# A change to a kernel

A Trainium2 kernel in Tile. Each change is traced through the code before it is run; then its result is given, and at the end why.

## The inputs

From the reference program:

~~~python
D_MODEL = 1024
BATCH = 1
SEQ = 512
DEPTH = 2
HEAD_DIM = 64
ATT_HEADS = 6
CONV_GROUPS = 4
RWKV_HEADS = 6
ATT_W = ATT_HEADS * HEAD_DIM
CONV_W = CONV_GROUPS * HEAD_DIM
RWKV_W = RWKV_HEADS * HEAD_DIM
D_MIX = ATT_W + CONV_W + RWKV_W
DIFF_HALF = HEAD_DIM // 2
CONV_K = 3
DECAY_LORA = 64
ICLR_LORA = 64
GATE_LORA = 128
RWKV_SPLITS = (RWKV_W, RWKV_W, RWKV_W, DECAY_LORA, ICLR_LORA, GATE_LORA)
RWKV_COLS = 3 * RWKV_W + DECAY_LORA + ICLR_LORA + GATE_LORA
N_IN = 3 * ATT_W + 3 * CONV_W + RWKV_COLS
D_FF = 4 * D_MODEL
Q_BLOCK = 128
NORM_EPS = 1e-6
GN_EPS = 64e-5
kernel_name = 'hymba_diffattn_shortconv_rwkv7'
_drawn_inputs = setup_inputs
def setup_inputs(seed: int = 0) -> dict:
    key = jax.random.key(seed)
    ks = iter(jax.random.split(key, 32))
    f32 = jnp.float32
    nrm = lambda shape, scale: jax.random.normal(next(ks), shape, f32) * scale
    uni = lambda shape: jax.random.uniform(next(ks), shape, f32)
    L = DEPTH
    return {
        'x': nrm((BATCH, SEQ, D_MODEL), 1.0),
        'norm_mix_g': 1.0 + nrm((L, D_MODEL), 0.02),
        'w_in': nrm((L, D_MODEL, N_IN), D_MODEL ** -0.5),
        'lam_q1': nrm((L, DIFF_HALF), 0.1),
        'lam_k1': nrm((L, DIFF_HALF), 0.1),
        'lam_q2': nrm((L, DIFF_HALF), 0.1),
        'lam_k2': nrm((L, DIFF_HALF), 0.1),
        'subln_g': 1.0 + nrm((L, HEAD_DIM), 0.02),
        'conv_w': nrm((L, CONV_K, CONV_W), CONV_K ** -0.5),
        'shift_mu': uni((L, RWKV_COLS)),
        'rwkv_w0': -6.0 + 5.0 * uni((L, RWKV_W)),
        'rwkv_w_up': nrm((L, DECAY_LORA, RWKV_W), 0.1 * DECAY_LORA ** -0.5),
        'rwkv_a0': nrm((L, RWKV_W), 0.1),
        'rwkv_a_up': nrm((L, ICLR_LORA, RWKV_W), 0.5 * ICLR_LORA ** -0.5),
        'rwkv_g_up': nrm((L, GATE_LORA, RWKV_W), GATE_LORA ** -0.5),
        'rwkv_k_k': 0.85 + nrm((L, RWKV_W), 0.02),
        'rwkv_k_a': 1.0 + nrm((L, RWKV_W), 0.02),
        'rwkv_r_k': nrm((L, RWKV_HEADS, HEAD_DIM), 0.1),
        'lnx_g': 1.0 + nrm((L, RWKV_W), 0.02),
        'lnx_b': nrm((L, RWKV_W), 0.02),
        'w_out': nrm((L, D_MIX, D_MODEL), D_MIX ** -0.5),
        'norm_mlp_g': 1.0 + nrm((L, D_MODEL), 0.02),
        'w_mlp_up': nrm((L, D_MODEL, D_FF), D_MODEL ** -0.5),
        'w_mlp_down': nrm((L, D_FF, D_MODEL), D_FF ** -0.5),
        'final_norm_g': 1.0 + nrm((D_MODEL,), 0.02),
    }
def setup_inputs(seed=0):
    import zlib
    import numpy as np
    out = dict(_drawn_inputs(seed))
    spreads = {}
    factors = {'lam_q1': 4.0,
     'subln_g': 4.887,
     'rwkv_w_up': 8.0,
     'rwkv_a0': 3.852,
     'rwkv_k_k': 5.642,
     'rwkv_k_a': 6.025,
     'lnx_g': 8.0,
     'lnx_b': 7.828,
     'final_norm_g': 2.87}
    for name, (base, spread) in spreads.items():
        noise = np.random.default_rng([zlib.crc32(name.encode()), seed]).standard_normal(out[name].shape)
        drawn = base * np.exp(spread * noise) if base else spread * noise
        out[name] = __import__('jax').numpy.asarray(drawn.astype(out[name].dtype))
    for name, factor in factors.items():
        out[name] = (out[name] * factor).astype(out[name].dtype)
    return out
~~~

## The kernel

This version passes the check below. Parts that the changes do not touch are left out, as marked.

~~~python
import math
from contextlib import ExitStack
import numpy as np
import concourse.bass as bass
import concourse.tile as tile
from concourse import mybir
from concourse._compat import with_exitstack
F32 = mybir.dt.float32
F32R = mybir.dt.float32r
BF16 = mybir.dt.bfloat16
I32 = mybir.dt.int32
AF = mybir.ActivationFunctionType
ALU = mybir.AluOpType
AX = mybir.AxisListType
PSUM = bass.MemoryType.PSUM
L = 2
D = 1024
S = 512
P = 128
NK = D // P
NB = S // P
C = 64
NCH = S // C
HD = 64
ATT_H = 6
EPS = 1e-6
GN_EPS = 64e-5
NG_IN = 26
# ... lines 29 to 40 stand in the diff
    c = np.zeros((P, N_CST), np.float32)
    i = np.arange(P)
    same = (i[:, None] // C) == (i[None, :] // C)
    c[:, K_ID:K_ID + P] = np.eye(P)
    c[:, K_TRI:K_TRI + P] = np.where(same & (i[:, None] <= i[None, :]), -math.exp(-0.5), 0.0)
    c[:, K_CENT:K_CENT + P] = np.eye(P) - np.where(same, 1.0 / HD, 0.0)
    c[:, K_BONE:K_BONE + P] = same
    s = (i % C)[:, None]
# ... lines 49 to 58 stand in the diff
    return c
@with_exitstack
def tile_trunk(ctx: ExitStack, tc: tile.TileContext, xT, wts, prm_d, cst_d, lora_d, gup_d, lam_d, fin_d, out):
    nc = tc.nc
    act, dve, pool, pe = nc.scalar, nc.vector, nc.gpsimd, nc.tensor
# ... lines 64 to 69 stand in the diff
    xv = xT.rearrange("(j p) s -> j p s", p=P)
    for j in range(NK):
        nc.sync.dma_start(x[j], xv[j])
    prm = [cp.tile([P, N_PRM], F32, tag=f"prm{l}", name=f"prm{l}") for l in range(L)]
    for l in range(L):
        nc.scalar.dma_start(prm[l], prm_d[l])
    cst = cp.tile([P, N_CST], F32, tag="cst", name="cst")
    nc.scalar.dma_start(cst, cst_d)
    fin = cp.tile([P, NK], F32, tag="fin", name="fin")
    nc.scalar.dma_start(fin, fin_d)
    lamr = cp.tile([P, L, 2, 2, 32], F32, tag="lamr", name="lamr")
    nc.scalar.dma_start(lamr.rearrange("p a b c d -> p (a b c d)"),
                        lam_d.unsqueeze(0).to_broadcast([P, L * 128]))
    ident = cst[:, K_ID:K_ID + P]
    tri = cst[:, K_TRI:K_TRI + P]
    cent = cst[:, K_CENT:K_CENT + P]
    bone = cst[:, K_BONE:K_BONE + P]
    gmask = cst[:, K_GM:K_GM + P]
    bo2 = cst[:, K_BO2:K_BO2 + 2]
    ones1 = cp.tile([P, 1], F32, tag="ones1", name="ones1")
# ... lines 90 to 92 left out
    causb = cp.tile([P, P], BF16, tag="causb", name="causb")
    dve.tensor_copy(causb, cst[:, K_CAUS:K_CAUS + P])
    drv = []
    for l in range(L):
        d = cp.tile([P, 16], F32, tag=f"drv{l}", name=f"drv{l}")
        dve.tensor_scalar(d[:, 0:11], prm[l][:, C_MU:C_MU + 11], -1.0, 1.0, ALU.mult, ALU.add)
        dve.tensor_scalar(d[:, 11:14], prm[l][:, C_KA:C_KA + 3], -1.0, 1.0, ALU.mult, ALU.add)
        li = 0.8 - 0.6 * math.exp(-0.3 * l)
        dve.tensor_scalar(d[:, 14:15], prm[l][:, C_SUB:C_SUB + 1], 1.0 - li, None, ALU.mult)
        drv.append(d)
    lpr = cp.tile([P, L, 2, 32], F32, tag="lpr", name="lpr")
    dve.tensor_tensor(lpr, lamr[:, :, :, 0, :], lamr[:, :, :, 1, :], ALU.mult)
    lsum = cp.tile([P, L, 2], F32, tag="lsum", name="lsum")
    dve.tensor_reduce(lsum, lpr, AX.X, ALU.add)
    lexp = cp.tile([P, L, 2], F32, tag="lexp", name="lexp")
    nlam = cp.tile([P, L], F32, tag="nlam", name="nlam")
    def lam_exp():
        act.activation(lexp.rearrange("p a b -> p (a b)"), lsum.rearrange("p a b -> p (a b)"), AF.Exp)
        for l in range(L):
# ... lines 112 to 133 stand in the diff
        if mx is None:
            dve.tensor_scalar(xx, xin, mul, add, ALU.mult, ALU.add)
        else:
            dve.tensor_scalar(xx, xin, mx, None, ALU.max)
        dve.tensor_scalar(t.bitcast(I32), xx.bitcast(I32), 1, None, ALU.logical_shift_right)
        dve.tensor_scalar(y.bitcast(I32), t.bitcast(I32), -1, 0x5F3759DF, ALU.mult, ALU.add)
        for _ in range(3):
            dve.tensor_tensor(t, y, y, ALU.mult)
            dve.scalar_tensor_tensor(t, t, -0.5, xx, ALU.mult, ALU.mult)
            dve.scalar_tensor_tensor(y, t, 1.5, y, ALU.add, ALU.mult)
    def act_split(hi, lo, src):
        act.copy(hi, src)
        dve.tensor_tensor(lo, src, hi.bitcast(F32), ALU.subtract)
    nrm = {}
    def norm_tile(j, key):
        sq = wp.tile([P, S], F32, tag="sq", bufs=2, name=f"sq{key}_{j}")
        act.activation(sq, x[j], AF.Square)
        if j == 0:
            acc = wp.tile([P, S], F32, tag="acc", bufs=1, name=f"acc{key}")
            nrm[key] = acc
            pool.tensor_copy(acc, sq)
        else:
# ... lines 156 to 169 stand in the diff
        act.copy(rs, rb)
        return rs
    def scaled(j, gcol, key):
        hi = cp.tile([P, S], F32R, tag=f"ahi{j}", name=f"ahi{key}_{j}")
        lo = cp.tile([P, S], F32R, tag=f"alo{j}", name=f"alo{key}_{j}")
# ... lines 175 to 192 stand in the diff
    acts = [scaled(j, prm[0][:, C_GMIX + j:C_GMIX + j + 1], "m0") for j in range(NK)]
    for l in range(L):
        pr = prm[l]
        dr = drv[l]
        wbase = l * NG
# ... lines 198 to 204 stand in the diff
            rs = None
            def proj(g, name):
                nonlocal rs
                pt = psum("mm", 2, f"pj{l}_{g}")
                mm3(pt, weights(wbase + g), acts)
# ... lines 210 to 217 stand in the diff
                dve.memset(p[:, 0:1], 0.0)
                dve.tensor_tensor(p[:, 1:], pt, rs, ALU.mult)
                d = tmp(f"d{name}")
# ... lines 221 to 238 stand in the diff
                av.append(a)
            zg = shifted(25, 10, tmp("zg"), "g")
            sgd = mp.tile([P, S], F32, tag="sgd", name=f"sgd{l}")
# ... lines 242 to 244 left out
            mixed = [None] * NK
            def mix_out(j, src):
                hi = cp.tile([P, S], F32R, tag=f"ahi{j}", name=f"mhi{l}_{j}")
                lo = cp.tile([P, S], F32R, tag=f"alo{j}", name=f"mlo{l}_{j}")
                act_split(hi, lo, src)
                mixed[j] = (hi, lo)
            def rwkv_pair(t):
                n = f"{l}_{t}"
                zk = shifted(18 + t, 3 + t, tmp(f"zk{t}"), f"k{t}")
                zr = shifted(15 + t, 0 + t, tmp(f"zr{t}"), f"r{t}")
                zvp = mp.tile([P, C + S], F32, tag="zv", bufs=1, name=f"zv{n}")
                dve.memset(zvp[:, :C], 0.0)
                zv = shifted(21 + t, 6 + t, zvp[:, C:], f"v{t}")
# ... lines 258 to 276 stand in the diff
                act.activation(t1, a, AF.Identity, scale=pr[:, C_KA + t:C_KA + t + 1], bias=dr[:, 11 + t:12 + t])
                k2 = tmp(f"k2{t}")
                pool.tensor_tensor(k2, zk, t1, ALU.mult)
                bb = tmp(f"bb{t}")
# ... lines 281 to 443 stand in the diff
                q = mp.tile([P, S], F32, tag="q", bufs=1, name=f"q{n}")
                dve.scalar_tensor_tensor(q, pq, 32 ** -0.5, rs, ALU.mult, ALU.mult)
                pk = proj(3 + t, f"kk{t}")
# ... lines 447 to 469 stand in the diff
                            dve.tensor_reduce(mxx, sc[:, :nk], AX.X, ALU.max, negate=True)
                            p_ = mp.tile([P, S], F32, tag="pp", bufs=3, name=f"pp{n}_{h}_{b}_{e}")
                            act.activation(p_[:, :nk], sc[:, :nk], AF.Exp, bias=mxx, accum_out=sm[:, e:e + 1])
                            pp.append(p_)
                        dve.reciprocal(sm[:, 2:4], sm[:, 0:2])
                        dve.tensor_tensor(sm[:, 3:4], sm[:, 3:4], nlam[:, l:l + 1], ALU.mult)
# ... lines 476 to 507 stand in the diff
            fp = mx.enter_context(tc.tile_pool(name=f"fp{l}", bufs=1))
            RING = 10
            mids = {}
            rs2 = None
            def up(i):
                pt = psum("mm", 2, f"up{l}_{i}")
                mm3(pt, weights(wbase + NG_IN + NG_OUT + i), acts)
                r = fp.tile([P, S], F32, tag="r", bufs=2, name=f"r{l}_{i}")
                act.activation(r, pt, AF.Relu)
                m = fp.tile([P, S], F32, tag="m", bufs=2, name=f"m{l}_{i}")
                dve.tensor_tensor(m, pt, r, ALU.mult)
                hi = fp.tile([P, S], F32R, tag="mh", bufs=RING, name=f"mh{l}_{i}")
                lo = fp.tile([P, S], F32R, tag="ml", bufs=RING, name=f"ml{l}_{i}")
                act.copy(hi, m)
                pool.tensor_tensor(lo, m, hi.bitcast(F32), ALU.subtract)
                mids[i] = (hi, lo)
            done = 0
            for g in range(4):
                while done < min(32, 8 * g + RING):
                    up(done)
                    done += 1
                    if rs2 is None:
                        rs2 = norm_stat(key, square=True)
                for j in range(NK):
                    pt = psum("mm", 2, f"dn{l}_{g}_{j}")
                    mm3(pt, weights(wbase + NG_IN + NG_OUT + NG_UP + 8 * g + j), [mids[8 * g + k] for k in range(8)])
                    dd = fp.tile([P, S], F32, tag="dd", bufs=3, name=f"dd{l}_{g}_{j}")
                    dve.tensor_tensor(dd, pt, rs2, ALU.mult)
                    (dve if g == 3 else pool).tensor_tensor(x[j], x[j], dd, ALU.add)
                    if g == 3:
                        norm_tile(j, f"m{l + 1}")
        if l + 1 < L:
            acts = [scaled(j, prm[l + 1][:, C_GMIX + j:C_GMIX + j + 1], f"m{l + 1}") for j in range(NK)]
# ... lines 541 to 547 stand in the diff
    return np.ascontiguousarray(v.reshape(-1, P).T)
def _layout(inputs):
    a = {k: np.asarray(v) for k, v in inputs.items()}
    xT = np.ascontiguousarray(a["x"].reshape(S, D).T)
    def groups(w):
        k, n = w.shape
        return w.reshape(k // P, P, n // P, P).transpose(2, 1, 0, 3)
    w = np.empty((L * NG, P, NK, P), np.float32)
    for l in range(L):
# ... lines 557 to 563 stand in the diff
        for g in range(4):
            w[b + 8 * g:b + 8 * g + 8] = groups(a["w_mlp_down"][l][g * D:(g + 1) * D])
    prm = np.zeros((L, P, N_PRM), np.float32)
    lora = np.zeros((L, P, 2, 384), np.float32)
    for l in range(L):
# ... lines 569 to 574 left out
        for c, name in ((C_A0, "rwkv_a0"), (C_KK, "rwkv_k_k"), (C_KA, "rwkv_k_a"), (C_LG, "lnx_g"), (C_LB, "lnx_b")):
# ... lines 576 to 582 left out
    return {
        "xT": xT,
        "wts": w.reshape(L * NG, P, NK * P),
        "prm": prm,
        "cst": _constants(),
# ... lines 588 to 591 left out
    }
def kernel(**inputs):
# ... lines 594 to 600 stand in the diff
        tile_trunk(tc, *args)
    r = _run(nc, [arrays], core_ids=[0])
    got = r.results[0]["outT"]
    return np.ascontiguousarray(got.T).reshape(1, S, D)
~~~

## The check

Each version is built for the chip and then run in the instruction-level simulator with its race detector on. The run must end, and the outputs must be finite and agree with the reference within bounds. A version can fail by a data race, a semaphore race, a deadlock, NaN or inf, wrong values, a read of memory that it has not written, or a refusal by the build. The simulator fills memory that was never written with NaN and refuses most reads of bytes that still belong to an earlier tile. Tile gives a tile its slot at its first write; tiles of one tag take their slots in the order in which the code first writes them, while other ready work may be reordered; a deadlock over slots is found when the kernel is built. The race detector takes semaphore waits and drains, with what follows from them, as order. Queue order serves between TensorE's matmuls and transposes, except in the row-tile case below; on another engine it does not order a compute instruction's write after an earlier compute instruction's read, whatever the distance. It also counts as data races, when nothing orders them, two engines on one PSUM bank and 32-partition quadrant, reads included; two matmuls from different row tiles of one tiling mode into one bank and quadrant; and two Pool instructions in which different Q7 cores both read or both write the same 16 partitions, the cores being counted from each operand's start partition. A wait on an engine's compute instruction covers its earlier compute instructions. Most reads of SBUF or PSUM bytes last written under another tensor's name are refused, padding included.

## Change 1, to the kernel above

~~~diff
--- before.py
+++ after.py
@@ -29,12 +29,17 @@
 NG_OUT = 8
 NG_UP = 32
 NG_DN = 32
+K_ORD = (0, 5, 3, 1, 6, 4, 2, 7)
+K_EARLY = 6
+INV_LAG = 0
+ORDER = "R0 A0 C0 R0 R1 A0 R0 A1 C1 R1 R2 A1 R1 A2 O0 O2 R2 A2 O4 O6 R2"
 NG = NG_IN + NG_OUT + NG_UP + NG_DN
 C_GMIX, C_GMLP, C_SUB, C_CONV, C_MU = 0, 8, 16, 17, 23
 C_A0, C_KK, C_KA, C_RK, C_LG, C_LB = 34, 37, 40, 43, 46, 49
 N_PRM = 52
 K_ID, K_TRI, K_CENT, K_BONE, K_GM, K_LV = 0, 128, 256, 384, 512, 640
-K_CAUS = K_LV + 6 * C
+K_M16 = K_LV + C
+K_CAUS = K_M16 + C
 K_BO2 = K_CAUS + 128
 N_CST = K_BO2 + 2
 def _constants():
@@ -49,10 +54,9 @@
     t = np.arange(C)[None, :]
     c[:, K_GM:K_GM + C] = s < t
     c[:, K_GM + C:K_GM + 2 * C] = s <= t
-    for n in range(6):
-        m = 1 << n
-        c[:, K_LV + n * C:K_LV + (n + 1) * C] = (
-            (s // (2 * m) == t // (2 * m)) & ((s // m) % 2 == 0) & ((t // m) % 2 == 1))
+    m = 16
+    c[:, K_LV:K_LV + C] = (s // (2 * m) == t // (2 * m)) & ((s // m) % 2 == 0) & ((t // m) % 2 == 1)
+    c[:, K_M16:K_M16 + C] = s // m == t // m
     c[:, K_CAUS:K_CAUS + P] = np.where(i[None, :] <= i[:, None], 0.0, -3.0e38)
     c[:, K_BO2] = i < C
     c[:, K_BO2 + 1] = i >= C
@@ -64,6 +68,7 @@
     cp = ctx.enter_context(tc.tile_pool(name="cp", bufs=1))
     wp = ctx.enter_context(tc.tile_pool(name="wp", bufs=2))
     ps = ctx.enter_context(tc.tile_pool(name="ps", bufs=2, space=PSUM))
+    dp = ctx.enter_context(tc.tile_pool(name="dp", bufs=2, space=bass.MemoryType.DRAM))
     def psum(tag, bufs, name):
         return ps.tile([P, 512], F32, tag=tag, bufs=bufs, name=name)
     x = [cp.tile([P, S], F32, tag=f"x{j}", name=f"x{j}") for j in range(NK)]
@@ -112,22 +117,26 @@
             li = 0.8 - 0.6 * math.exp(-0.3 * l)
             dve.tensor_tensor(nlam[:, l:l + 1], lexp[:, l, 1:2], lexp[:, l, 0:1], ALU.subtract)
             dve.tensor_scalar(nlam[:, l:l + 1], nlam[:, l:l + 1], 1.0, -li, ALU.mult, ALU.add)
+    WB = 3
     def weights(g, k0=0, k1=NK):
-        n = k1 - k0
-        raw = wp.tile([P, NK, P], F32, tag="raw", bufs=2, name=f"raw{g}_{k0}")
-        nc.sync.dma_start(raw[:, :n].rearrange("p k c -> p (k c)"), wts[g, :, k0 * P:k1 * P])
-        hi = wp.tile([P, NK, P], F32R, tag="whi", bufs=2, name=f"whi{g}_{k0}")
-        lo = wp.tile([P, NK, P], F32R, tag="wlo", bufs=2, name=f"wlo{g}_{k0}")
-        act.copy(hi[:, :n], raw[:, :n])
-        dve.tensor_tensor(lo[:, :n], raw[:, :n], hi[:, :n].bitcast(F32), ALU.subtract)
-        return hi, lo
-    def mm3(out_ps, w, acts, k0=0):
-        hi, lo = w
+        for a in range(k0, k1, 4):
+            n = min(4, k1 - a)
+            raw = wp.tile([P, 4, P], F32, tag="raw", bufs=WB, name=f"raw{g}_{a}")
+            nc.sync.dma_start(raw[:, :n].rearrange("p k c -> p (k c)"), wts[g, :, a * P:(a + n) * P])
+            hi = wp.tile([P, 4, P], F32R, tag="whi", bufs=WB, name=f"whi{g}_{a}")
+            lo = wp.tile([P, 4, P], F32R, tag="wlo", bufs=WB, name=f"wlo{g}_{a}")
+            act.copy(hi[:, :n], raw[:, :n])
+            dve.tensor_tensor(lo[:, :n], raw[:, :n], hi[:, :n].bitcast(F32), ALU.subtract)
+            for k in range(n):
+                yield hi[:, k], lo[:, k]
+    last_mm = []
+    def mm3(out_ps, w, acts):
         n = len(acts)
-        for k, (ahi, alo) in enumerate(acts):
-            pe.matmul(out_ps, hi[:, k], ahi, start=(k == 0), stop=False)
-            pe.matmul(out_ps, hi[:, k], alo, start=False, stop=False)
-            pe.matmul(out_ps, lo[:, k], ahi, start=False, stop=(k == n - 1))
+        for k, ((whi, wlo), (ahi, alo)) in enumerate(zip(w, acts)):
+            pe.matmul(out_ps, whi, ahi, start=(k == 0), stop=False)
+            pe.matmul(out_ps, whi, alo, start=False, stop=False)
+            ins = pe.matmul(out_ps, wlo, ahi, start=False, stop=(k == n - 1))
+            last_mm.append(ins.ins)
     def rsqrt(y, xin, n, mul, add, mx=None):
         xx = cp.tile([P, 24], F32, tag="rsx", bufs=2, name="rsx")[:, :n]
         t = cp.tile([P, 24], F32, tag="rst", bufs=2, name="rst")[:, :n]
@@ -156,14 +165,14 @@
             pool.tensor_tensor(nrm[key], nrm[key], sq, ALU.add)
     def norm_stat(key, square=False):
         acc = nrm[key]
-        pt = psum("sm", 4, f"pss{key}")
+        pt = psum("rp", 2, f"pss{key}")
         for b in range(NB):
             pe.matmul(pt[:, b:b + 1], acc[:, b * P:(b + 1) * P], ones1, start=True, stop=True)
         r = cp.tile([P, NB], F32, tag="rr", bufs=2, name=f"rr{key}")
         rsqrt(r, pt[:, :NB], NB, 1.0 / D, EPS)
         if square:
             dve.tensor_tensor(r, r, r, ALU.mult)
-        rb = psum("sm", 4, f"prb{key}")
+        rb = psum("rp", 2, f"prb{key}")
         for b in range(NB):
             pe.matmul(rb[:, b * P:(b + 1) * P], r[:, b:b + 1].to_broadcast([P, P]), ident, start=True, stop=True)
         rs = cp.tile([P, S], F32, tag="rs", bufs=1, name=f"rs{key}")
@@ -175,18 +184,17 @@
         act.activation(hi, x[j], AF.Identity, scale=gcol)
         dve.scalar_tensor_tensor(lo, x[j], gcol, hi.bitcast(F32), ALU.mult, ALU.subtract)
         return hi, lo
-    def head_stat(prod, key):
-        pt = psum("sm", 4, f"phs{key}")
+    def head_stat(prod, key, tag, bufs):
+        pt = psum(tag, bufs, f"phs{key}")
         for b in range(NB):
             pe.matmul(pt[:, 2 * b:2 * b + 2], prod[:, b * P:(b + 1) * P], bo2, start=True, stop=True)
         return pt[:, :2 * NB]
-    def head_bcast(r, key):
-        rb = psum("sm", 4, f"phb{key}")
-        rw = cp.tile([P, 2 * NB, HD], F32, tag="rw", bufs=1, name=f"rw{key}")
-        pool.tensor_copy(rw, r.unsqueeze(2).to_broadcast([P, 2 * NB, HD]))
+    def head_bcast(r, key, tag, bufs):
+        rb = psum(tag, bufs, f"phb{key}")
+        rw = cp.tile([P, 2 * NB, HD], F32, tag="rw", bufs=2, name=f"rw{key}")
+        act.copy(rw, r.unsqueeze(2).to_broadcast([P, 2 * NB, HD]))
         for b in range(NB):
-            pe.matmul(rb[:, b * P:(b + 1) * P], rw[:, 2 * b:2 * b + 2].rearrange("p h f -> p (h f)"),
-                      ident, start=True, stop=True)
+            pe.transpose(rb[:, b * P:(b + 1) * P], rw[:, 2 * b:2 * b + 2].rearrange("p h f -> p (h f)"), ident)
         return rb
     for j in range(NK):
         norm_tile(j, "m0")
@@ -198,7 +206,7 @@
         key = f"m{l}"
         with ExitStack() as mx:
             mp = mx.enter_context(tc.tile_pool(name=f"mp{l}", bufs=1))
-            lor = mp.tile([P, 2, 384], F32, tag="lor", name=f"lor{l}")
+            lor = mp.tile([P, 2, 384], F32, tag="pT", bufs=1, name=f"lor{l}")
             nc.scalar.dma_start(lor, lora_d[l])
             gup = mp.tile([P, 384], F32, tag="gup", name=f"gup{l}")
             nc.scalar.dma_start(gup, gup_d[l])
@@ -210,8 +218,8 @@
                 if rs is None:
                     rs = norm_stat(key)
                 return pt
-            def tmp(name, bufs=8):
-                return mp.tile([P, S], F32, tag="tmp", bufs=bufs, name=f"{name}_{l}")
+            def tmp(name, tag="tp", bufs=7):
+                return mp.tile([P, S], F32, tag=tag, bufs=bufs, name=f"{name}_{l}")
             def shifted(g, n, out, name):
                 pt = proj(g, name)
                 p = mp.tile([P, S + 1], F32, tag="pe1", bufs=2, name=f"p{name}_{l}")
@@ -221,18 +229,18 @@
                 act.activation(d, p[:, 1:], AF.Identity, scale=dr[:, n:n + 1])
                 dve.scalar_tensor_tensor(out, p[:, :S], pr[:, C_MU + n:C_MU + n + 1], d, ALU.mult, ALU.add)
                 return out
-            zwa = shifted(24, 9, mp.tile([P, S], F32, tag="zwa", name=f"zwa{l}"), "wa")
-            th = mp.tile([C + 1, S], F32, tag="th", name=f"th{l}")
+            zwa = shifted(24, 9, tmp("zwa"), "wa")
+            th = tmp("th")
             act.activation(th[:C], zwa[:C], AF.Tanh)
             dve.memset(th[C:C + 1], 1.0)
             sg = mp.tile([P, NB, 384], F32, tag="sg", name=f"sg{l}")
             for b in range(NB):
-                pw = psum("sm", 4, f"pw{l}_{b}")
-                pe.matmul(pw[:, :384], th[:, b * P:(b + 1) * P], lor[:C + 1, 0], start=True, stop=True)
+                pw = psum("rp", 2, f"pw{l}_{b}")
+                pe.matmul(pw[:, :384], th[:C + 1, b * P:(b + 1) * P], lor[:C + 1, 0], start=True, stop=True)
                 act.activation(sg[:, b], pw[:, :384], AF.Sigmoid)
             av = []
             for t in range(3):
-                pa = psum("sm", 4, f"pa{l}_{t}")
+                pa = psum("rp", 2, f"pa{l}_{t}")
                 pe.matmul(pa, lor[C:, 1, t * P:(t + 1) * P], zwa[C:], start=True, stop=True)
                 a = mp.tile([P, S], F32, tag="av", bufs=3, name=f"av{l}_{t}")
                 act.activation(a, pa, AF.Sigmoid, bias=pr[:, C_A0 + t:C_A0 + t + 1])
@@ -258,19 +266,21 @@
                 a = av[t]
                 dx = mp.tile([P, NCH, C + 1], F32, tag="dx", name=f"dx{n}")
                 di = tmp(f"di{t}")
-                pl = psum("sm", 4, f"pl{n}")
+                pl = psum("rp", 2, f"pl{n}")
                 for b in range(NB):
                     pe.matmul(pl[:, b * P:(b + 1) * P], sg[:, b, t * P:(t + 1) * P], tri, start=True, stop=True)
                 dve.memset(dx[:, :, 0:1], 1.0)
                 act.activation(dx[:, :, 1:], pl.rearrange("p (c s) -> p c s", s=C), AF.Exp)
                 act.activation(di, pl, AF.Exp, scale=-1.0)
+                dc = mp.tile([P, NCH], F32, tag="dc", bufs=2, name=f"dc{n}")
+                pool.tensor_copy(dc, dx[:, :, C])
                 sq = tmp(f"ksq{t}")
                 kcol = pr[:, C_KK + t:C_KK + t + 1]
                 act.activation(sq, zk, AF.Square, scale=kcol)
-                st = head_stat(sq, f"k{n}")
-                rk = cp.tile([P, 2 * NB], F32, tag="rh", bufs=2, name=f"rk{n}")
+                st = head_stat(sq, f"k{n}", "rp", 2)
+                rk = cp.tile([P, 2 * NB], F32, tag="rk", bufs=2, name=f"rk{n}")
                 rsqrt(rk, st, 2 * NB, 1.0, 0.0, mx=1e-24)
-                rb = head_bcast(rk, f"k{n}")
+                rb = head_bcast(rk, f"k{n}", "rp", 2)
                 kkn = tmp(f"kkn{t}")
                 dve.scalar_tensor_tensor(kkn, zk, kcol, rb, ALU.mult, ALU.mult)
                 t1 = tmp(f"t1{t}")
@@ -281,163 +291,202 @@
                 pool.tensor_tensor(bb, kkn, a, ALU.mult)
                 pd = tmp(f"pd{t}")
                 dve.scalar_tensor_tensor(pd, zr, pr[:, C_RK + t:C_RK + t + 1], k2, ALU.mult, ALU.mult)
-                pb = psum("sm", 4, f"pb{n}")
+                pb = psum("rp", 2, f"pb{n}")
                 pe.matmul(pb, bone, pd, start=True, stop=True)
-                bon = mp.tile([P, S], F32, tag="bon", bufs=1, name=f"bon{n}")
+                bon = mp.tile([P, S], F32, tag="bon", bufs=2, name=f"bon{n}")
                 dve.tensor_tensor(bon, pb, zv, ALU.mult)
-                ar = mp.tile([P, NCH, 2, C], F32, tag="ar", bufs=1, name=f"ar{n}")
                 c3 = lambda ap: ap.rearrange("p (c s) -> p c s", s=C)
-                dve.scalar_tensor_tensor(ar[:, :, 0], c3(kkn), -1.0, dx[:, :, :C], ALU.mult, ALU.mult)
-                pool.tensor_tensor(ar[:, :, 1], c3(zr), dx[:, :, 1:], ALU.mult)
+                wk = mp.tile([P, NCH, 2, 3, C], F32, tag="wk", bufs=2, name=f"wk{n}")
                 bk = mp.tile([P, NCH, 2, C], F32, tag="bk", bufs=1, name=f"bk{n}")
                 for h in range(2):
                     r = slice(h * C, (h + 1) * C)
-                    dve.tensor_tensor(bk[r, :, h], c3(k2)[r], c3(di)[r], ALU.mult)
-                    pool.tensor_tensor(bk[r, :, 1 - h], c3(bb)[r], c3(di)[r], ALU.mult)
-                vs = mp.tile([P, NCH, 2, HD], F32, tag="vs", bufs=1, name=f"vs{n}")
-                pv = psum("sm", 4, f"pv{n}")
-                pv2 = psum("sm", 4, f"pw2{n}")
-                pv3 = psum("sm", 4, f"pw3{n}")
+                    dve.scalar_tensor_tensor(wk[r, :, h, 0], c3(kkn)[r], -1.0, dx[r, :, :C], ALU.mult, ALU.mult)
+                    pool.tensor_tensor(wk[r, :, h, 2], c3(zr)[r], dx[r, :, 1:], ALU.mult)
+                    pool.tensor_tensor(bk[r, :, h], c3(bb)[r], c3(di)[r], ALU.mult)
+                    dve.tensor_tensor(bk[r, :, 1 - h], c3(k2)[r], c3(di)[r], ALU.mult)
+                vs = mp.tile([P, NCH, 2, HD], F32, tag="vs", bufs=2, name=f"vs{n}")
+                pv = psum("rp", 2, f"pv{n}")
+                pv2 = psum("rp", 2, f"pw2{n}")
                 for b in range(NB):
                     pe.transpose(pv[:, b * P:(b + 1) * P], zvp[:, C + b * P:C + (b + 1) * P], ident)
                     pe.transpose(pv2[:, b * P:(b + 1) * P], zvp[:, b * P:(b + 1) * P], ident)
+                q4 = lambda ap: ap.rearrange("p (b h v) -> p b h v", h=2, v=HD)
+                dve.tensor_copy(vs[:C, 0::2, 1], q4(pv)[:C, :, 1])
+                act.copy(vs[C:, 1::2, 0], q4(pv)[C:, :, 0])
+                act.copy(vs[C:, 0::2, 0], q4(pv2)[C:, :, 0])
+                dve.tensor_copy(vs[:C, 1:7:2, 1], q4(pv2)[:C, 1:4, 1])
+                pv3 = psum("rp", 2, f"pw3{n}")
                 pe.transpose(pv3[:C, :P], zvp[:, C + 7 * C:], ident)
-                q4 = lambda ap: ap.rearrange("p (b h v) -> p b h v", h=2, v=HD)
-                dve.tensor_copy(vs[:C, 0::2, 0], q4(pv)[:C, :, 0])
-                act.copy(vs[C:, 1::2, 1], q4(pv)[C:, :, 1])
-                act.copy(vs[C:, 0::2, 1], q4(pv2)[C:, :, 1])
-                dve.tensor_copy(vs[:C, 1:7:2, 0], q4(pv2)[:C, 1:4, 0])
-                act.copy(vs[:C, 7, 0], pv3[:C, 0:HD])
-                kb = mp.tile([P, NCH, P], F32, tag="kb", bufs=1, name=f"kb{n}")
+                act.copy(vs[:C, 7, 1], pv3[:C, HD:P])
+                kb = mp.tile([P, NCH, P], F32, tag="kb", bufs=2, name=f"kb{n}")
                 for q in range(2):
-                    pk = psum("sm", 4, f"pk{n}_{q}")
+                    pk = psum("rp", 2, f"pk{n}_{q}")
                     for i in range(4):
                         pe.transpose(pk[:, i * P:(i + 1) * P],
                                      bk[:, 4 * q + i].rearrange("p a s -> p (a s)"), ident)
                     act.copy(kb[:, 4 * q:4 * q + 4], pk.rearrange("p (c f) -> p c f", f=P))
-                gm = mp.tile([P, NCH, 2, 2, C], F32, tag="gm", bufs=1, name=f"gm{n}")
+                nn = mp.tile([P, NCH, C], F32, tag="nn", bufs=1, name=f"nn{n}")
                 for q in range(2):
                     for h in range(2):
                         r = slice(h * C, (h + 1) * C)
-                        pg = psum("sm", 4, f"pg{n}_{q}_{h}")
+                        o = slice((1 - h) * C, (2 - h) * C)
+                        cs = slice(4 * q, 4 * q + 4)
+                        pg = psum("rp", 2, f"pg{n}_{q}_{h}")
                         for i in range(4):
                             c = 4 * q + i
-                            pe.matmul(pg[:, i * P:(i + 1) * P],
-                                      bk[r, c].rearrange("p a s -> p (a s)"),
-                                      ar[r, c].rearrange("p a s -> p (a s)"), start=True, stop=True)
-                        dve.tensor_tensor(gm[:, 4 * q:4 * q + 4, h].rearrange("p c a s -> p c (a s)"),
-                                          pg.rearrange("p (g f) -> p g f", f=P),
-                                          gmask.unsqueeze(1).to_broadcast([P, 4, P]), ALU.mult)
-                nn = mp.tile([P, NCH, C], F32, tag="nn", bufs=1, name=f"nn{n}")
-                pool.tensor_copy(nn[C:], gm[C:, :, 0, 0])
-                pool.tensor_copy(nn[:C], gm[:C, :, 1, 0])
-                lv = lambda m: cst[:, K_LV + m * C:K_LV + (m + 1) * C].unsqueeze(1).to_broadcast([P, NCH, C])
-                xi = mp.tile([P, NCH, C], F32, tag="xi", bufs=2, name=f"xi{n}_0")
-                dve.tensor_tensor(xi, nn, lv(0), ALU.mult)
-                for h in range(2):
-                    r = slice(h * C, (h + 1) * C)
-                    dve.tensor_tensor(xi[r], xi[r], ident[r, r].unsqueeze(1).to_broadcast([C, NCH, C]), ALU.add)
-                for m in range(1, 6):
-                    ee = mp.tile([P, NCH, C], F32, tag="ee", bufs=2, name=f"ee{n}_{m}")
-                    pool.tensor_tensor(ee, nn, lv(m), ALU.mult)
-                    yi = mp.tile([P, NCH, C], F32, tag="yi", bufs=2, name=f"yi{n}_{m}")
-                    dve.transpose(yi.rearrange("p c s -> p (c s)"), xi.rearrange("p c s -> p (c s)"))
-                    px = psum("sm", 4, f"px{n}_{m}")
+                            pe.matmul(pg[:, i * P:(i + 1) * P], bk[r, c].rearrange("p a s -> p (a s)"),
+                                      wk[r, c, h, 0::2], start=True, stop=True)
+                        g4 = pg.rearrange("p (c a s) -> p c a s", a=2, s=C)
+                        act.copy(nn[r, cs], g4[r, :, 0])
+                        dve.tensor_tensor(wk[o, cs, h, 0], g4[o, :, 0],
+                                          gmask[o, :C].unsqueeze(1).to_broadcast([C, 4, C]), ALU.mult)
+                        dve.tensor_tensor(wk[:, cs, h, 1], g4[:, :, 1],
+                                          gmask[:, C:].unsqueeze(1).to_broadcast([P, 4, C]), ALU.mult)
+                B = 16
+                m16 = cst[:, K_M16:K_M16 + C]
+                nm = mp.tile([P, NCH, C], F32, tag="ee", bufs=1, name=f"nm{n}")
+                pool.tensor_tensor(nm, nn, m16.unsqueeze(1).to_broadcast([P, NCH, C]), ALU.mult)
+                nd = mp.tile([P, NCH, B], F32, tag="nd", bufs=1, name=f"nd{n}")
+                dve.tensor_reduce(nd, nm.rearrange("p c (i s) -> p c s i", s=B), AX.X, ALU.add)
+                dn = dp.tile([NCH, P, B], F32, tag="dn", bufs=2, name=f"dn{n}")
+                nc.sync.dma_start(dn.rearrange("c p s -> p c s"), nd)
+                nb = mp.tile([C, B, B], F32, tag="nb", bufs=1, name=f"nb{n}")
+                nc.sync.dma_start(nb, dn.rearrange("c (i r) s -> (c i) r s", r=B))
+                xb = mp.tile([C, B, B], F32, tag="xb", bufs=1, name=f"xb{n}")
+                pool.memset(xb, 0.0)
+                pool.memset(xb.rearrange("p r s -> p (r s)")[:, 0::B + 1], 1.0)
+                for k in range(B - 1, 0, -1):
+                    m = B - k
+                    tt = mp.tile([C, B * B // 4], F32, tag="tt", bufs=1, name=f"tt{n}_{k}")
+                    t3 = tt[:, :k * m].rearrange("p (r s) -> p r s", s=m)
+                    pool.tensor_tensor(t3, nb[:, :k, k:k + 1].to_broadcast([C, k, m]),
+                                       xb[:, k:k + 1, k:].to_broadcast([C, k, m]), ALU.mult)
+                    pool.tensor_tensor(xb[:, :k, k:], xb[:, :k, k:], t3, ALU.add)
+                dm = dp.tile([NCH, P, B], F32, tag="dm", bufs=2, name=f"dm{n}")
+                nc.sync.dma_start(dm.rearrange("c (i r) s -> (c i) r s", r=B), xb)
+                xd = mp.tile([P, NCH, B], F32, tag="xd", bufs=1, name=f"xd{n}")
+                nc.sync.dma_start(xd, dm.rearrange("c p s -> p c s"))
+                yield
+                x16 = mp.tile([P, NCH, C], F32, tag="x16", bufs=1, name=f"x16_{n}")
+                dve.tensor_tensor(x16.rearrange("p c (i s) -> p c i s", s=B),
+                                  xd.unsqueeze(2).to_broadcast([P, NCH, C // B, B]),
+                                  m16.rearrange("p (i s) -> p i s", s=B).unsqueeze(1).to_broadcast([P, NCH, C // B, B]),
+                                  ALU.mult)
+                flat = lambda ap: ap.rearrange("p c s -> p (c s)")
+                lv = cst[:, K_LV:K_LV + C].unsqueeze(1).to_broadcast([P, NCH, C])
+                ee = mp.tile([P, NCH, C], F32, tag="ee", bufs=1, name=f"ee{n}")
+                pool.tensor_tensor(ee, nn, lv, ALU.mult)
+                yi = mp.tile([P, NCH, C], F32, tag="yi", bufs=1, name=f"yi{n}")
+                dve.transpose(flat(yi), flat(x16))
+                px = psum("rp", 2, f"px{n}")
+                with tc.issue_after(last_mm[-1 - INV_LAG]):
                     for c in range(NCH):
                         for h in range(2):
                             r = slice(h * C, (h + 1) * C)
                             pe.matmul(px[r, c * C:(c + 1) * C], ee[r, c], yi[r, c], start=True, stop=True)
-                    rt = mp.tile([P, NCH, C], F32, tag="rt", bufs=1, name=f"rt{n}_{m}")
-                    act.copy(rt, px.rearrange("p (c s) -> p c s", s=C))
-                    px2 = psum("sm", 4, f"py{n}_{m}")
-                    for c in range(NCH):
-                        for h in range(2):
-                            r = slice(h * C, (h + 1) * C)
-                            pe.matmul(px2[r, c * C:(c + 1) * C], rt[r, c], xi[r, c], start=True, stop=True)
-                    xn = mp.tile([P, NCH, C], F32, tag="xi", bufs=2, name=f"xi{n}_{m}")
-                    dve.tensor_tensor(xn, px2.rearrange("p (c s) -> p c s", s=C), xi, ALU.add)
-                    xi = xn
-                py = psum("yy", 1, f"pyy{n}")
-                st = None
+                rt = mp.tile([P, NCH, C], F32, tag="rt", bufs=1, name=f"rt{n}")
+                act.copy(rt, c3(px))
+                px2 = psum("rp", 2, f"py{n}")
                 for c in range(NCH):
-                    pu = psum("sm", 4, f"pu{n}_{c}")
                     for h in range(2):
                         r = slice(h * C, (h + 1) * C)
-                        o = slice((1 - h) * C, (2 - h) * C)
-                        pe.matmul(pu[o, 0:C], gm[r, c, h, 0], vs[r, c, h], start=True, stop=(c == 0))
-                        if c:
-                            pe.matmul(pu[o, 0:C], ar[r, c, 0], st[r], start=False, stop=True)
+                        pe.matmul(px2[r, c * C:(c + 1) * C], rt[r, c], x16[r, c], start=True, stop=True)
+                xi = mp.tile([P, NCH, C], F32, tag="xi", bufs=1, name=f"xi{n}")
+                dve.tensor_tensor(xi, c3(px2), x16, ALU.add)
+                yj = mp.tile([P, NCH, C], F32, tag="yi", bufs=1, name=f"yj{n}")
+                dve.transpose(flat(yj), flat(xi))
+                px = psum("rp", 2, f"pz{n}")
+                H = C // 2
+                for c in range(NCH):
+                    for h in range(2):
+                        u0, u1 = slice(h * C, h * C + H), slice(h * C + H, (h + 1) * C)
+                        pe.matmul(px[u1, c * H:(c + 1) * H], nn[u0, c, H:], yj[u0, c, :H], start=True, stop=True)
+                rt2 = mp.tile([P, NCH, H], F32, tag="rt", bufs=1, name=f"rt2{n}")
+                for h in range(2):
+                    u1 = slice(h * C + H, (h + 1) * C)
+                    act.copy(rt2[u1], px[u1, :NCH * H].rearrange("p (c s) -> p c s", s=H))
+                px2 = psum("rp", 2, f"pzz{n}")
+                for c in range(NCH):
+                    for h in range(2):
+                        u0, u1 = slice(h * C, h * C + H), slice(h * C + H, (h + 1) * C)
+                        pe.matmul(px2[u0, c * H:(c + 1) * H], rt2[u1, c], xi[u1, c, H:], start=True, stop=True)
+                for h in range(2):
+                    u0 = slice(h * C, h * C + H)
+                    act.copy(xi[u0, :, H:], px2[u0, :NCH * H].rearrange("p (c s) -> p c s", s=H))
+                yield
+                py = psum("yy", 1, f"pyy{n}")
+                RO = [(slice(0, C), slice(C, P)), (slice(C, P), slice(0, C))]
+                for c in range(NCH):
+                    pu = psum("rc", 1, f"pu{n}_{c}")
+                    for h, (r, o) in enumerate(RO):
+                        q = slice(0, P) if c else o
+                        pe.matmul(pu[r, 0:C], wk[q, c, h, 0], vs[q, c, h], start=True, stop=True)
                     u = mp.tile([P, HD], F32, tag="u", bufs=2, name=f"u{n}_{c}")
                     dve.tensor_copy(u, pu[:, 0:C])
-                    for h in range(2):
-                        o = slice((1 - h) * C, (2 - h) * C)
-                        pe.matmul(pu[o, C:2 * C], xi[o, c], u[o], start=True, stop=True)
-                    dve.tensor_copy(vs[C:, c, 0], pu[C:, C:2 * C])
-                    act.copy(vs[:C, c, 1], pu[:C, C:2 * C])
-                    for h in range(2):
-                        r = slice(h * C, (h + 1) * C)
-                        pe.matmul(py[r, c * C:(c + 1) * C], vs[:, c, h], gm[:, c, h, 1], start=True, stop=(c == 0))
-                        if c:
-                            pe.matmul(py[r, c * C:(c + 1) * C], st[r], ar[r, c, 1], start=False, stop=True)
+                    dcol = dc[:, c:c + 1]
+                    if 0 < c < NCH - 1:
+                        sd = mp.tile([P, HD], F32, tag="sd", bufs=2, name=f"sd{n}_{c}")
+                    if c:
+                        for h, (r, o) in enumerate(RO):
+                            pe.matmul(py[r, c * C:(c + 1) * C], vs[r, c, h], wk[r, c, h, 2], start=True, stop=False)
+                            if c < NCH - 1:
+                                if h == 0:
+                                    dve.tensor_scalar(sd[r], vs[r, c, h], dcol[r], None, ALU.mult)
+                                else:
+                                    act.activation(sd[r], vs[r, c, h], AF.Identity, scale=dcol[r])
+                    for h, (r, o) in enumerate(RO):
+                        pe.matmul(pu[r, C:2 * C], xi[r, c], u[r], start=True, stop=True)
+                    dve.tensor_copy(vs[:C, c, 0], pu[:C, C:2 * C])
+                    act.copy(vs[C:, c, 1], pu[C:, C:2 * C])
                     if c < NCH - 1:
-                        for h in range(2):
-                            r = slice(h * C, (h + 1) * C)
-                            pe.matmul(pu[r, 2 * C:3 * C], kb[:, c, h * C:(h + 1) * C], vs[:, c, h], start=True, stop=True)
-                        ns = mp.tile([P, HD], F32, tag="st", bufs=2, name=f"st{n}_{c}")
-                        dcol = dx[:, c, C:C + 1]
-                        if c == 0:
-                            dve.tensor_scalar(ns, pu[:, 2 * C:3 * C], dcol, None, ALU.mult)
-                        else:
-                            sd = mp.tile([P, HD], F32, tag="sd", bufs=2, name=f"sd{n}_{c}")
-                            pool.tensor_scalar(sd, st, dcol, None, ALU.mult)
-                            dve.scalar_tensor_tensor(ns, pu[:, 2 * C:3 * C], dcol, sd, ALU.mult, ALU.add)
-                        st = ns
-                y = tmp(f"y{t}")
+                        for h, (r, o) in enumerate(RO):
+                            pe.matmul(pu[r, 2 * C:3 * C], kb[:, c, r], vs[:, c, h], start=True, stop=True)
+                        for h, (r, o) in enumerate(RO):
+                            if c == 0:
+                                dve.tensor_scalar(vs[r, c + 1, h], pu[r, 2 * C:3 * C], dcol[r], None, ALU.mult)
+                            else:
+                                dve.scalar_tensor_tensor(vs[r, c + 1, h], pu[r, 2 * C:3 * C], dcol[r], sd[r],
+                                                         ALU.mult, ALU.add)
+                    for h, (r, o) in enumerate(RO):
+                        pe.matmul(py[r, c * C:(c + 1) * C], vs[:, c, h], wk[:, c, h, 1], start=(c == 0), stop=True)
+                y = tmp(f"y{t}", "ty", 2)
                 act.copy(y, py)
-                pc = psum("sm", 4, f"pc{n}")
+                pc = psum("rc", 1, f"pc{n}")
                 pe.matmul(pc, cent, y, start=True, stop=True)
-                ysq = tmp(f"ysq{t}")
+                ysq = tmp(f"ysq{t}", "ty", 2)
                 act.activation(ysq, pc, AF.Square)
-                yc = tmp(f"yc{t}")
+                yc = tmp(f"yc{t}", "ty", 2)
                 act.activation(yc, pc, AF.Identity, scale=pr[:, C_LG + t:C_LG + t + 1])
-                st = head_stat(ysq, f"y{n}")
-                ry = cp.tile([P, 2 * NB], F32, tag="rh", bufs=2, name=f"ry{n}")
+                st = head_stat(ysq, f"y{n}", "rc", 1)
+                ry = cp.tile([P, 2 * NB], F32, tag="ry", bufs=2, name=f"ry{n}")
                 rsqrt(ry, st, 2 * NB, 1.0 / HD, GN_EPS)
-                rb = head_bcast(ry, f"y{n}")
-                yn = tmp(f"yn{t}")
-                dve.tensor_tensor(yn, yc, rb, ALU.mult)
-                yo = tmp(f"yo{t}")
-                dve.scalar_tensor_tensor(yo, yn, pr[:, C_LB + t:C_LB + t + 1], bon, ALU.add, ALU.add)
-                pgt = psum("sm", 4, f"pgt{n}")
+                rb = head_bcast(ry, f"y{n}", "rc", 1)
+                dve.tensor_tensor(yc, yc, rb, ALU.mult)
+                dve.scalar_tensor_tensor(yc, yc, pr[:, C_LB + t:C_LB + t + 1], bon, ALU.add, ALU.add)
+                pgt = psum("rc", 1, f"pgt{n}")
                 pe.matmul(pgt, gup[:, t * P:(t + 1) * P], sgd, start=True, stop=True)
-                ym = tmp(f"ym{t}")
-                dve.tensor_tensor(ym, yo, pgt, ALU.mult)
-                mix_out(5 + t, ym)
-            for t in range(3):
-                rwkv_pair(t)
-            for i in range(2):
+                dve.tensor_tensor(yc, yc, pgt, ALU.mult)
+                mix_out(5 + t, yc)
+            def conv(i):
                 pc_ = proj(11 + i, f"c{i}")
-                cc = tmp(f"cc{i}")
+                cc = tmp(f"cc{i}", "tc", 2)
                 dve.tensor_tensor(cc, pc_, rs, ALU.mult)
                 pu_ = proj(13 + i, f"u{i}")
-                uu = tmp(f"uu{i}")
+                uu = tmp(f"uu{i}", "tc", 2)
                 dve.tensor_tensor(uu, pu_, rs, ALU.mult)
                 z = mp.tile([P, S + 2], F32, tag="cz", bufs=1, name=f"cz{l}_{i}")
                 dve.memset(z[:, 0:2], 0.0)
                 pool.tensor_tensor(z[:, 2:], cc, uu, ALU.mult)
                 pb_ = proj(9 + i, f"b{i}")
-                bg = tmp(f"bg{i}")
+                bg = tmp(f"bg{i}", "tc", 2)
                 dve.tensor_tensor(bg, pb_, rs, ALU.mult)
                 tap = lambda j: pr[:, C_CONV + 2 * j + i:C_CONV + 2 * j + i + 1]
-                y0 = tmp(f"cy{i}")
+                y0 = tmp(f"cy{i}", "tc", 2)
                 act.activation(y0, z[:, 0:S], AF.Identity, scale=tap(0))
-                y1 = tmp(f"cya{i}")
-                dve.scalar_tensor_tensor(y1, z[:, 1:S + 1], tap(1), y0, ALU.mult, ALU.add)
-                y2 = tmp(f"cyb{i}")
-                dve.scalar_tensor_tensor(y2, z[:, 2:S + 2], tap(2), y1, ALU.mult, ALU.add)
-                y3 = tmp(f"cyc{i}")
-                pool.tensor_tensor(y3, y2, bg, ALU.mult)
-                mix_out(3 + i, y3)
+                dve.scalar_tensor_tensor(y0, z[:, 1:S + 1], tap(1), y0, ALU.mult, ALU.add)
+                dve.scalar_tensor_tensor(y0, z[:, 2:S + 2], tap(2), y0, ALU.mult, ALU.add)
+                pool.tensor_tensor(y0, y0, bg, ALU.mult)
+                mix_out(3 + i, y0)
             def att_pair(t):
                 n = f"{l}_{t}"
                 pq = proj(t, f"q{t}")
@@ -447,23 +496,26 @@
                 k = mp.tile([P, S], F32, tag="k", bufs=1, name=f"k{n}")
                 dve.tensor_tensor(k, pk, rs, ALU.mult)
                 pv = proj(6 + t, f"vv{t}")
-                vf = tmp(f"vf{t}")
+                vf = tmp(f"vf{t}", "ta", 2)
                 dve.tensor_tensor(vf, pv, rs, ALU.mult)
                 v = mp.tile([P, NB, P], F32, tag="v", bufs=1, name=f"v{n}")
-                pt = psum("at", 1, f"pvt{n}")
+                pt = psum("at", 2, f"pvt{n}")
                 for b in range(NB):
                     pe.transpose(pt[:, b * P:(b + 1) * P], vf[:, b * P:(b + 1) * P], ident)
                 act.copy(v, pt.rearrange("p (b f) -> p b f", f=P))
-                po = psum("yy", 1, f"po{n}")
+                yield
+                pTs = []
+                koff = (0, 4, 7, 9)
                 for h in range(2):
-                    pT = mp.tile([P, NB, S], F32, tag="pT", bufs=1, name=f"pT{n}_{h}")
+                    pT = mp.tile([P, 10, P], F32, tag="pT", bufs=1, name=f"pT{n}_{h}")
+                    pTs.append(pT)
                     for b in range(NB):
                         nk = (b + 1) * P
                         pp = []
                         sm = mp.tile([P, 4], F32, tag="sm4", bufs=4, name=f"sm{n}_{h}_{b}")
                         for e in range(2):
                             r = slice(h * C + e * 32, h * C + e * 32 + 32)
-                            sc = psum("at", 1, f"sc{n}_{h}_{b}_{e}")
+                            sc = psum("at", 2, f"sc{n}_{h}_{b}_{e}")
                             pe.matmul(sc[:, :nk], q[r, b * P:(b + 1) * P], k[r, :nk], start=True, stop=False)
                             pe.matmul(sc[:, b * P:nk], idb, causb, start=False, stop=True)
                             mxx = mp.tile([P, 1], F32, tag="mx", bufs=4, name=f"mx{n}_{h}_{b}_{e}")
@@ -476,32 +528,48 @@
                         dve.tensor_scalar(pp[0][:, :nk], pp[0][:, :nk], sm[:, 2:3], None, ALU.mult)
                         dve.scalar_tensor_tensor(pp[0][:, :nk], pp[1][:, :nk], sm[:, 3:4], pp[0][:, :nk],
                                                  ALU.mult, ALU.add)
-                        ptt = psum("at", 1, f"ptt{n}_{h}_{b}")
+                        ptt = psum("at", 2, f"ptt{n}_{h}_{b}")
                         for kk in range(b + 1):
                             pe.transpose(ptt[:, kk * P:(kk + 1) * P], pp[0][:, kk * P:(kk + 1) * P], ident)
-                        act.copy(pT[:, :b + 1, b * P:(b + 1) * P],
-                                 ptt[:, :nk].rearrange("p (k q) -> p k q", q=P))
+                        for kk in range(b + 1):
+                            act.copy(pT[:, koff[kk] + b - kk], ptt[:, kk * P:(kk + 1) * P])
+                po = psum("at", 2, f"po{n}")
+                for h in range(2):
                     r = slice(h * C, (h + 1) * C)
                     for kk in range(NB):
-                        pe.matmul(po[r, kk * P:], v[:, kk, r], pT[:, kk, kk * P:], start=(kk == 0), stop=(kk == NB - 1))
-                osq = tmp(f"osq{t}")
+                        pe.matmul(po[r, kk * P:], v[:, kk, r],
+                                  pTs[h][:, koff[kk]:koff[kk] + NB - kk].rearrange("p b q -> p (b q)"),
+                                  start=(kk == 0), stop=(kk == NB - 1))
+                osq = tmp(f"osq{t}", "ta", 2)
                 act.activation(osq, po, AF.Square)
-                os_ = tmp(f"os{t}")
+                os_ = tmp(f"os{t}", "ta", 2)
                 act.activation(os_, po, AF.Identity, scale=dr[:, 14:15])
-                st = head_stat(osq, f"o{n}")
-                ro = cp.tile([P, 2 * NB], F32, tag="rh", bufs=2, name=f"ro{n}")
+                st = head_stat(osq, f"o{n}", "at", 2)
+                ro = cp.tile([P, 2 * NB], F32, tag="ro", bufs=2, name=f"ro{n}")
                 rsqrt(ro, st, 2 * NB, 1.0 / HD, EPS)
-                rb = head_bcast(ro, f"o{n}")
-                om = tmp(f"om{t}")
+                rb = head_bcast(ro, f"o{n}", "at", 2)
+                om = tmp(f"om{t}", "ta", 2)
                 dve.tensor_tensor(om, os_, rb, ALU.mult)
                 mix_out(t, om)
-            for t in range(3):
-                att_pair(t)
-            for j in range(NK):
-                pt = psum("mm", 2, f"po1_{l}_{j}")
-                mm3(pt, weights(wbase + NG_IN + j), mixed)
-                dve.tensor_tensor(x[j], pt, x[j], ALU.add)
-                norm_tile(j, f"f{l}")
+            def out_proj(k0, k1, js):
+                for j in js:
+                    pt = psum("mm", 2, f"po{l}_{j}_{k0}")
+                    mm3(pt, weights(wbase + NG_IN + j, k0, k1), [mixed[k] for k in K_ORD[k0:k1]])
+                    dve.tensor_tensor(x[j], pt, x[j], ALU.add)
+                    if k1 == NK:
+                        norm_tile(j, f"f{l}")
+            rw, at = [rwkv_pair(t) for t in range(3)], [att_pair(t) for t in range(3)]
+            for step in ORDER.split():
+                n = int(step[1:])
+                if step[0] == "R":
+                    next(rw[n], None)
+                elif step[0] == "A":
+                    next(at[n], None)
+                elif step[0] == "C":
+                    conv(n)
+                elif step[0] == "O":
+                    out_proj(0, K_EARLY, range(n, n + 2))
+            out_proj(K_EARLY, NK, range(NK))
         key = f"f{l}"
         acts = [scaled(j, pr[:, C_GMLP + j:C_GMLP + j + 1], key) for j in range(NK)]
         with ExitStack() as mx:
@@ -541,7 +609,7 @@
     rs = norm_stat(f"m{L}")
     ov = out.rearrange("(j p) s -> j p s", p=P)
     for j in range(NK):
-        o = wp.tile([P, S], F32, tag="ob", bufs=2, name=f"ob{j}")
+        o = wp.tile([P, S], F32, tag="sq", bufs=2, name=f"ob{j}")
         dve.scalar_tensor_tensor(o, x[j], fin[:, j:j + 1], rs, ALU.mult, ALU.mult)
         nc.sync.dma_start(ov[j], o)
 def _cols(v):
@@ -557,7 +625,7 @@
         b = l * NG
         w[b:b + NG_IN] = groups(a["w_in"][l])
         b += NG_IN
-        w[b:b + NG_OUT] = groups(a["w_out"][l])
+        w[b:b + NG_OUT] = groups(a["w_out"][l])[:, :, K_ORD]
         b += NG_OUT
         w[b:b + NG_UP] = groups(a["w_mlp_up"][l])
         b += NG_UP
@@ -594,7 +662,7 @@
     import concourse.bacc as _bacc
     from concourse.bass_utils import run_bass_kernel_spmd as _run
     arrays = _layout(inputs)
-    nc = _bacc.Bacc("TRN2", target_bir_lowering=False, num_devices=1)
+    nc = _bacc.Bacc("TRN2", target_bir_lowering=False, num_devices=1, dynamic_dma_scratch_size=1024)
     args = [nc.dram_tensor(n, a.shape, mybir.dt.from_np(a.dtype), kind="ExternalInput").ap() for n, a in arrays.items()]
     args.append(nc.dram_tensor("outT", (D, S), F32, kind="ExternalOutput").ap())
     with tile.TileContext(nc) as tc:
~~~

### Trace

1. The diff, hunk by hunk.
- Constants: `K_ORD`, `K_EARLY`, `ORDER`; the mask table shrinks to one level plus `K_M16`.
- A DRAM pool `dp` is added.
- `weights` becomes a generator over 4-tile pieces, tags raw/whi/wlo with 3 slots; `mm3` records `last_mm`.
- `norm_stat`, `head_stat`, `head_bcast` move to tags rp, rc, at; the broadcast uses `pe.transpose`; `rw` has 2 slots.
- `lor` shares tag `pT`, `bufs=1`; `tmp` gets tag tp with 7 slots, or ty/tc/ta with 2.
- `rwkv_pair` becomes a three-stage generator: new `wk`, `vs` layout, 16x16 inverse through DRAM, state kept in `vs`.
- `att_pair` becomes a two-stage generator: `pT` is packed as [P, 10, P], both heads are collected in `pTs`, and `po` moves to tag at after the head loop.
- `out_proj` is split 6+2; the host permutes `w_out`; output tiles use tag sq; DMA scratch is 1024.

2. PSUM banks. Tags: mm 2, rp 2, yy 1, rc 1, at 2, total 8, which is exactly the 8 banks. The old sm tag must be gone: every `psum("sm"` line in the printed hunks is replaced. Closed.

3. SBUF space. cp: x 16384, ahi/alo 32768, cst 898*4 = 3592, rs 2048, rw 4096, with small tiles about 62.3 KB. wp: 9*2048 + 4096 + 2048 = 24576. mp: pT 5120, gup 1536, tp 14336, pe1 about 4160, sg 6144, av 6144, sgd 2048, zv 2304, dx 2080, bon 4096, wk 24576, bk 4096, vs 8192, kb 8192, nn, ee, x16, yi, rt, xi 2048 each, nd/nb/xb/tt/xd 3328, ty/tc/ta 12288, cz 2056, q/k/v 6144, pp 6144, dc/u/sd/sm4/mx 1344: about 136.6 KB. The sum is near 223.5 thousand bytes. The Trainium skill's SBUF page gives 224 KiB active, 229376 bytes; less 1024 of scratch that is 228352. It fits by more than 4 KiB.

4. Weight order. Host: `groups(a["w_out"][l])[:, :, K_ORD]` permutes axis 2, the k tile. Device: `[mixed[k] for k in K_ORD[k0:k1]]`. The early part needs mixed 0,5,3,1,6,4. At O0 the order has finished A0, A1, C0, C1, R0 and R1, giving 0, 1, 3, 4, 5, 6. Indices 2 and 7 come from A2 and R2, before the final call. With k0=6, `range(6, 8, 4)` gives one piece of n=2. Consistent.

5. Could tag tp with 7 slots lock up? In the pair, live tiles at `k2` are zk, zr, di, kkn, t1, k2: 6. At `pd` they are zr, di, kkn, k2, bb, pd: 6. Slots come from a free pool, so 7 suffice.

6. Chunk loop, c=0. `q = o`; `pu[0:64, 0:64]` contracts rows 64:128, where `wk[o,...,h,0]` holds the masked product and `vs[C:, 0, 0]` holds v from `pv2`. Both are written. The next write `pu[r, C:2C]` comes from the other row tile into the same bank and quadrant, but it reads `u`, which the copy of `pu` made, so a semaphore separates them. At c=3 `vs[r, 3, h]` holds the state from c=2; `py` with `start=True` sets its columns, and the final `py` matmul has `start=False` and accumulates. The PSUM page's zero region clears other columns' bits only, and those are complete. At c=7 no new state is formed. Sound.

7. Layout of v for c=7: `pv3[:C, HD:P]` feeds `vs[:C, 7, 1]`; `vs[C:, 7, 0]` comes from `1::2` of `pv`. Every chunk and head is covered.

8. Lifetimes over the generators. dx, nn, xd, xi have one slot. R1 stage 1 follows R0 stage 2, and the decay column was copied to `dc`; R1 stage 2 follows R0 stage 3. R2 stage 1 precedes R1 stage 3, so kb, vs, wk, bon, dc need two slots and have two. No lock there.

9. Attention, the same question for `pT`. `pT = mp.tile([P, 10, P], F32, tag="pT", bufs=1, ...)` is followed by `pTs.append(pT)`. Before, the `po` matmuls for h sat inside the head loop, so head 0's tile was finished with before head 1's first write. Now `po` and all its reads come after the loop. Does head 1's first write need head 0's slot? Yes: the tag has one slot, and `pTs[0]` is still to be read by the `po` matmuls of h=0.

10. Might those `po` matmuls be scheduled early, as they depend only on `pTs[0]` and `v`? Their output is `psum("at", 2, ...)`. Tiles of one tag are first written in code order, so `po` must follow every `sc` and `ptt` of head 1. Walking head 1:
- b=0: `sc` e=0 and e=1 are read and released; `ptt_1_0` is transposed into one at slot. Its release waits on `act.copy(pT[:, koff[kk] + b - kk], ptt...)`, the first write of head 1's `pT`, which waits on head 0's release.
- b=1: `sc` e=0 and e=1 pass in turn through the other at slot; `ptt_1_1` takes it. Its copies wait on the same `pT`.
- b=2: `sc_1_2_0` has no slot, as both are held. `po` stands behind it in the tag's order.
The cycle is: pT head 1 waits for the `po` reads of pT head 0; `po` waits for its at slot; at waits for `ptt_1_0` and `ptt_1_1` to be released; they wait for pT head 1. It holds on every schedule, in layer 0 at the second A0 step.

11. Correcting a possible escape: `lor` shares the tag and is [P, 2, 384], 3072 bytes, against 5120. It is released after the `pa` matmuls and lends no second slot; its own call also says `bufs=1`. The cycle stays.

12. Remaining places. `koff` (0,4,7,9): kk=0 uses 0..3, kk=1 4..6, kk=2 7..8, kk=3 9: exactly 10 blocks, all written. In the DRAM round trip, `dn` is a pool tile whose write and read are tracked. `xb` starts as identity: step 17 lands on the diagonal of 16x16. `tt` needs at most 8*8 = 64 elements, as `k * (16 - k)` peaks at 64 and the tile holds 64.

13. Weighing. The values, the PSUM budget and the scan close. The one fault is certain and structural: two live `pT` tiles on one slot, with `po` behind the at tag. Tile should find this while scheduling, before any simulation. The forecast is a deadlock at build.

Verdict before the run: it deadlocks (chance of passing: 4 in 100).

### Result

The version deadlocked.

~~~text
DeadlockException: Deadlock detected!
Tile mhi0_3_897 (needed by I-899, InstTensorCopy from kernel.py::154) is waiting for a slot of tag 'ahi3' of pool 'cp' (bufs=1); all of that tag's slots are held by ahim0_3_149.
Tile pv2_0_2214 (needed by I-2215, InstMemset from kernel.py::226) is waiting for a slot of tag 'pe1' of pool 'mp0' (bufs=2); all of that tag's slots are held by pk2_0_2125, pr2_0_2169.
Tile q0_1_1786 (needed by I-1787, InstTensorScalarPtr from kernel.py::494) is waiting for a slot of tag 'q' of pool 'mp0' (bufs=1); all of that tag's slots are held by q0_0_685.
Tile pj0_7_1827 (needed by I-1834, InstMatmult from kernel.py::136) is waiting for a slot of tag 'mm' of pool 'ps' (bufs=2); all of that tag's slots are held by pj0_1_1749, pj0_4_1788.
Tile whi12_4_1894 (needed by I-1896, InstTensorCopy from kernel.py::128) is waiting for a slot of tag 'whi' of pool 'wp' (bufs=3); all of that tag's slots are held by whi12_0_1876, whi7_0_1830, whi7_4_1848.
Tile k0_1_1825 (needed by I-1826, InstTensorTensor from kernel.py::497) is waiting for a slot of tag 'k' of pool 'mp0' (bufs=1); all of that tag's slots are held by k0_0_724.
Tile raw10_0_1955 (needed by I-1956, InstDMACopy from kernel.py::125) is waiting for a slot of tag 'raw' of pool 'wp' (bufs=3); all of that tag's slots are held by raw12_4_1892, raw14_0_1913, raw14_4_1931.
Tile pT0_0_1_1409 (needed by I-1431, InstTensorCopy from kernel.py::535) is waiting for a slot of tag 'pT' of pool 'mp0' (bufs=1); all of that tag's slots are held by pT0_0_0_1308.
Tile sc0_0_1_2_0_1457 (needed by I-1458, InstMatmult from kernel.py::519) is waiting for a slot of tag 'at' of pool 'ps' (bufs=2); all of that tag's slots are held by ptt0_0_1_0_1429, ptt0_0_1_1_1451.
If the tiles on a line above must be live at the same time, raise bufs= for their tag or give some of them another tag.
  line 668, in kernel: with tile.TileContext(nc) as tc:
~~~

## Trying a fix

Steps 9 and 10 name the cycle: `pT0_0_1` waits for `pT0_0_0`, while `ptt0_0_1_0` and `ptt0_0_1_1` hold tag `at` ahead of `po`. The `ahi3` line exposes a hidden slip: conv 0's waiting `y0` leaves conv 1 one `tc` slot for live `cc` and `uu`.

~~~diff
--- before.py
+++ after.py
@@ -473,9 +473,8 @@
                 dve.tensor_tensor(cc, pc_, rs, ALU.mult)
                 pu_ = proj(13 + i, f"u{i}")
-                uu = tmp(f"uu{i}", "tc", 2)
-                dve.tensor_tensor(uu, pu_, rs, ALU.mult)
                 z = mp.tile([P, S + 2], F32, tag="cz", bufs=1, name=f"cz{l}_{i}")
                 dve.memset(z[:, 0:2], 0.0)
-                pool.tensor_tensor(z[:, 2:], cc, uu, ALU.mult)
+                dve.tensor_tensor(z[:, 2:], pu_, rs, ALU.mult)
+                pool.tensor_tensor(z[:, 2:], z[:, 2:], cc, ALU.mult)
                 pb_ = proj(9 + i, f"b{i}")
                 bg = tmp(f"bg{i}", "tc", 2)
@@ -505,9 +504,8 @@
                 act.copy(v, pt.rearrange("p (b f) -> p b f", f=P))
                 yield
-                pTs = []
+                po = psum("at", 2, f"po{n}")
                 koff = (0, 4, 7, 9)
                 for h in range(2):
                     pT = mp.tile([P, 10, P], F32, tag="pT", bufs=1, name=f"pT{n}_{h}")
-                    pTs.append(pT)
                     for b in range(NB):
                         nk = (b + 1) * P
@@ -534,10 +532,8 @@
                         for kk in range(b + 1):
                             act.copy(pT[:, koff[kk] + b - kk], ptt[:, kk * P:(kk + 1) * P])
-                po = psum("at", 2, f"po{n}")
-                for h in range(2):
                     r = slice(h * C, (h + 1) * C)
                     for kk in range(NB):
                         pe.matmul(po[r, kk * P:], v[:, kk, r],
-                                  pTs[h][:, koff[kk]:koff[kk] + NB - kk].rearrange("p b q -> p (b q)"),
+                                  pT[:, koff[kk]:koff[kk] + NB - kk].rearrange("p b q -> p (b q)"),
                                   start=(kk == 0), stop=(kk == NB - 1))
                 osq = tmp(f"osq{t}", "ta", 2)
~~~

Head 0's `po` matmuls now precede head 1's `pT` write; `po` keeps one `at` slot and the other serves each `sc` and `ptt` in turn. Conv 1 empties all three projection tiles with one `tc` slot, so the remaining projections can release `ahi3`; its `y0` may wait harmlessly. Space does not grow, whereas a second `pT` costs 5120 bytes of a tight budget. Later waits in `ty` and `ta` should clear after A2's projections, but hidden races or value errors remain possible. Chance of passing: 77 in 100.

The patched version passed the check.

The patched version passed the check; it was not run on a chip. For the check, the patch cures the `pT` cycle by ending head 0's reads first. It puts the `po` matmuls back inside the head loop, as in the starting kernel, and in exchange `po` holds one `at` slot through head 1, leaving one for its `sc` and `ptt`. The conv hunk, which drops `uu`, was not tested alone, so the run does not prove it needed.

## Why change 1 failed

The rule is the stated slot rule: a slot is given at first write, in code order within a tag. In the starting kernel the `po` matmuls stood inside the head loop, so one `pT` slot was enough, and `po` was on tag `yy`, outside the queue of `sc` and `ptt`. The same rule governs conv: there `tmp` drew on one tag of 8 slots, which left room for a conv output, there `y3`, still waiting to be copied.

On a chip. The build stops while the instructions are being ordered, so no program exists and nothing reaches a chip.

The trace in hindsight. Steps 9 and 10 decided it, and the message confirms their cycle, including `sc` of block 2 waiting behind the two `ptt` tiles.

Step 13, "The one fault is certain", miscounts by the printed code: conv holds a second slot cycle, which no run showed: in the message `pj0_1` and `pj0_4` of attention pair 1 hold both `mm` slots, before conv 1 gets one. Conv 0's `y0` is held until `mhi0_3` can take `ahi3`, which needs every projection of the layer. Conv 1 needs `cc` and `uu` live together on the one `tc` slot left. The next projection's `bg` waits as well, both `mm` slots fill, and projections stop. The patched version writes the second factor straight into `z`, so `uu` is gone. No step followed `tc`.

Step 3's use of 1024 bytes of scratch is a guess about the builder.

To carry over. When a loop's consumer is moved after the loop, count the tiles that must now be live together against `bufs`, and check whether the consumer's own tile queues behind producers on the same tag. When outputs wait for slots that earlier inputs hold, count their source tiles as held too.
